# A change to a kernel

A Trainium2 kernel in Tile. Each change is traced through the code before it is run; then its result is given, and at the end why.

## The inputs

From the reference program:

~~~python
D_MODEL = 2048
BATCH = 1
SEQ = 256
DEPTH = 2
ALPHA = (2.0 * DEPTH) ** 0.25
BETA = (8.0 * DEPTH) ** -0.25
LN_EPS = 1e-5
HEAD_DIM = 64
N_HEADS = D_MODEL // HEAD_DIM
N_KV = N_HEADS // 8
GROUP = N_HEADS // N_KV
WINDOW = 128
BLOCK = 128
QKV_DIM = (N_HEADS + 2 * N_KV) * HEAD_DIM
POOL_WINDOWS = (2, 4, 8, 16)
N_POOL_GROUPS = len(POOL_WINDOWS)
POOL_GC = D_MODEL // N_POOL_GROUPS
N_KEYS = 128
N_EXPERTS = N_KEYS * N_KEYS
PEER_HEADS = 8
PEER_TOPK = 16
PEER_DK = 128
PEER_CHUNK = 128
N_ATTN_LAYERS = (DEPTH + 1) // 2
N_POOL_LAYERS = DEPTH // 2
kernel_name = "hybrid_swa_pool_peer_deepnorm"
_drawn_inputs = setup_inputs
def setup_inputs(seed: int = 0) -> dict:
    key = jax.random.key(seed)
    ks = jax.random.split(key, 14)
    f32 = jnp.float32
    x = jax.random.normal(ks[0], (BATCH, SEQ, D_MODEL), f32)
    w_qkv = jax.random.normal(ks[1], (N_ATTN_LAYERS, D_MODEL, QKV_DIM), f32) * D_MODEL ** -0.5
    col_scale = jnp.concatenate([jnp.ones(((N_HEADS + N_KV) * HEAD_DIM,), f32),
                                 jnp.full((N_KV * HEAD_DIM,), BETA, f32)])
    w_qkv = w_qkv * col_scale
    w_o = jax.random.normal(ks[2], (N_ATTN_LAYERS, N_HEADS * HEAD_DIM, D_MODEL), f32) * (
        (N_HEADS * HEAD_DIM) ** -0.5 * BETA)
    sinks = jax.random.normal(ks[3], (N_ATTN_LAYERS, N_HEADS), f32) * 0.5
    pool_w = jax.random.normal(ks[4], (N_POOL_LAYERS, N_POOL_GROUPS, POOL_GC, POOL_GC), f32) * (
        POOL_GC ** -0.5 * BETA)
    pool_scale = 1.0 + 0.02 * jax.random.normal(ks[5], (N_POOL_LAYERS, D_MODEL), f32)
    ln_gain = 1.0 + 0.02 * jax.random.normal(ks[6], (DEPTH, 2, D_MODEL), f32)
    ln_bias = 0.02 * jax.random.normal(ks[7], (DEPTH, 2, D_MODEL), f32)
    peer_w_query = jax.random.normal(ks[8], (DEPTH, D_MODEL, PEER_HEADS * 2 * PEER_DK), f32) * D_MODEL ** -0.5
    peer_sub_keys = jax.random.normal(ks[9], (DEPTH, PEER_HEADS, 2, N_KEYS, PEER_DK), f32) * PEER_DK ** -0.5
    peer_u = jax.random.normal(ks[10], (DEPTH, N_EXPERTS, D_MODEL), f32) * D_MODEL ** -0.5
    peer_v = jax.random.normal(ks[11], (DEPTH, N_EXPERTS, D_MODEL), f32) * (PEER_HEADS ** -0.5 * BETA)
    return {"x": x, "attn_w_qkv": w_qkv, "attn_w_o": w_o, "attn_sinks": sinks,
            "pool_w": pool_w, "pool_scale": pool_scale, "ln_gain": ln_gain, "ln_bias": ln_bias,
            "peer_w_query": peer_w_query, "peer_sub_keys": peer_sub_keys,
            "peer_u": peer_u, "peer_v": peer_v}
def setup_inputs(seed=0):
    import zlib
    import numpy as np
    out = dict(_drawn_inputs(seed))
    spreads = {}
    factors = {'attn_sinks': 6.853, 'pool_scale': 18.957}
    for name, (base, spread) in spreads.items():
        noise = np.random.default_rng([zlib.crc32(name.encode()), seed]).standard_normal(out[name].shape)
        drawn = base * np.exp(spread * noise) if base else spread * noise
        out[name] = __import__('jax').numpy.asarray(drawn.astype(out[name].dtype))
    for name, factor in factors.items():
        out[name] = (out[name] * factor).astype(out[name].dtype)
    return out
~~~

## The kernel

This version passes the check below. Parts that the changes do not touch are left out, as marked.

~~~python
import math
from contextlib import ExitStack
import numpy as np
import concourse.bass as bass
import concourse.tile as tile
from concourse import mybir
from concourse._compat import with_exitstack
F32 = mybir.dt.float32
BF = mybir.dt.bfloat16
F32R = mybir.dt.float32r
I32 = mybir.dt.int32
U32 = mybir.dt.uint32
AF = mybir.ActivationFunctionType
OP = mybir.AluOpType
AX = mybir.AxisListType
PSUM = bass.MemoryType.PSUM
D = 2048
T = 256
NCH = D // 128
HD = 64
NH = 32
NKV = 4
KEYS = 128
PH = 8
TOPK = 16
SLOTS = PH * TOPK
WINDOWS = (2, 4, 8, 16)
ALPHA = 4.0 ** 0.25
# ... lines 29 to 46 stand in the diff
    c = np.zeros((128, C_END), np.float32)
    p = np.arange(128)[:, None]
    f = np.arange(128)[None, :]
    c[:, C_ID:C_ID + 128] = p == f
    c[:, C_IO:C_IO + 128] = f
    c[:, C_PI] = np.arange(128)
    c[:, C_I16:C_I16 + 16] = np.arange(16)[None, :]
    dist = p + 128 - np.arange(256)[None, :]
    c[:, C_ND:C_ND + 256] = np.where((dist >= 0) & (dist < 128), -dist, -1e30)
    src = np.arange(256)[:, None]
    t = np.arange(256)[None, :]
    for g, w in enumerate(WINDOWS):
        cnt = np.minimum(t + 1, w)
        m = np.where((src <= t) & (src > t - w), 1.0 / cnt, 0.0) - (src == t)
# ... lines 61 to 63 left out
def rows(ap, n, offset=0):
    return bass.AP(tensor=ap.tensor, offset=ap.offset + offset, ap=[[0, 128], [1, n]])
@with_exitstack
def trunk(ctx: ExitStack, tc: tile.TileContext, I, out):
    nc = tc.nc
    sync, act, dve, pool, pe = nc.sync, nc.scalar, nc.vector, nc.gpsimd, nc.tensor
    cst = ctx.enter_context(tc.tile_pool(name="cst", bufs=1))
# ... lines 71 to 80 stand in the diff
        v = arena[0][:, off_kb * 256:off_kb * 256 + n]
# ... lines 82 to 97 stand in the diff
        w_count[0] += 1
        return carve(8 * k, 4, 512)
    ident = cst.tile([128, 128], F32, name="ident")
# ... lines 101 to 114 stand in the diff
        return t.rearrange("p a b -> p (a b)")
    def ln_stats():
        return [sm.tile([128, 4, 6], F32, name=f"st{c}", tag=f"st{c}") for c in range(2)]
    def layer_norm(st, gb, after=None):
        mv = sm.tile([128, 2, 2], F32, name="mv", tag="mv")
        for c in range(2):
            dve.bn_aggr(mv[:, c, :], st[c])
        v = sm.tile([128, 2], F32, name="v", tag="lnv")
        dve.tensor_scalar(v, mv[:, :, 1], EPS, None, op0=OP.add)
        r = sm.tile([128, 2], F32, name="r", tag="lnr")
        act.activation(r, v, AF.Sqrt)
        dve.reciprocal(r, r)
        q = sm.tile([128, 2], F32, name="q", tag="lnq")
        dve.tensor_tensor(q, r, r, op=OP.mult)
        dve.tensor_tensor(q, q, v, op=OP.mult)
# ... lines 130 to 159 stand in the diff
            pt = ps_g(2, T)
# ... lines 161 to 167 stand in the diff
        eng.tensor_tensor(lo, raw, hi.bitcast(F32), op=OP.subtract)
        return hi, lo
    def part(pair, *sl):
        return pair[0][sl], pair[1][sl]
    def matmul3(o, a, b, start, stop):
        pe.matmul(o, a[0], b[0], start=start, stop=False, skip_group_check=True)
        pe.matmul(o, a[0], b[1], start=False, stop=False, skip_group_check=True)
        pe.matmul(o, a[1], b[0], start=False, stop=stop, skip_group_check=True)
    def attention(fr):
        order = [("wqkv", g, p) for g in range(5) for p in range(8)] + [("wo", k, p) for k in range(4) for p in range(8)]
        loaded, parts = [], []
# ... lines 179 to 217 stand in the diff
            if True:
                p, i = divmod(d, 4)
                s, e = d == 0, d == NCH - 1
                w = next_w(d // 2)
                xc = part(xs[p], slice(None), i)
                for j in range(2):
                    matmul3(pk[:, j, :], part(w, slice(None), d % 2, slice(j * 128, (j + 1) * 128)), xc,
                            s and j == 0, e)
                for c in range(2):
                    matmul3(pv[:, c, :], part(xs[p], slice(None), i, slice(c * 128, (c + 1) * 128)),
                            part(w, slice(None), d % 2, slice(256, 512)), s and c == 0, e)
        for j in range(2):
            act.copy(kT[0:64, 2 * j, :], pk[0:64, j, :])
            act.copy(kT[64:128, 2 * j + 1, :], pk[64:128, j, :])
        act.copy(vt, pv)
        for j in range(2):
            sync.dma_start(kT[64:128, 2 * j, :], kT[0:64, 2 * j, :])
            sync.dma_start(kT[0:64, 2 * j + 1, :], kT[64:128, 2 * j + 1, :])
        def attend(G, qT):
            S = [fr.tile([128, 8, 128 * (n + 1)], F32, name=f"s{n}", tag=f"s{n}") for n in range(2)]
            hold = {}
            def score(n, m0):
                nk = 128 * (n + 1)
                per = 512 // nk
                pq = [ps_s(per, nk) for _ in range(2)]
                for r in range(2):
                    for m in range(per):
                        pe.matmul(pq[r][:, m, :], qT[64 * r:64 * r + 64, m0 + m, n * 128:(n + 1) * 128],
                                  kT[64 * r:64 * r + 64, G, :nk], start=True, stop=True)
                for m in range(per):
                    for r in range(2):
                        h = 2 * (m0 + m) + r
                        dve.scalar_tensor_tensor(S[n][:, h, :], nd[:, 256 - nk:], 8.0 * SLOPES[8 * G + h],
                                                 pq[r][:, m, :], op0=OP.mult, op1=OP.add)
            def soft(n):
                s = S[n]
                mx, nm, den, se = (sm.tile([128, 8], F32, name=k, tag=k, bufs=2) for k in ("mx", "nm", "den", "se"))
                dve.tensor_reduce(mx, s, axis=AX.X, op=OP.max)
                dve.tensor_tensor(mx, mx, sink8[:, 8 * G:8 * G + 8], op=OP.max)
                dve.tensor_scalar(nm, mx, -0.125, None, op0=OP.mult)
                dve.tensor_tensor(se, sink[:, 8 * G:8 * G + 8], nm, op=OP.add)
                for h in range(8):
                    act.activation(s[:, h, :], s[:, h, :], AF.Exp, bias=nm[:, h:h + 1], scale=0.125,
# ... lines 261 to 263 left out
            def norm(n):
                den, se = hold["den", n]
                dve.tensor_tensor(den, den, se, op=OP.add)
                dve.reciprocal(den, den)
                for h in range(8):
                    dve.tensor_scalar(S[n][:, h, :], S[n][:, h, :], den[:, h:h + 1], None, op0=OP.mult)
            def blocks(n, h0):
                nb = n + 1
                return [(h0 + k // nb, k % nb) for k in range(4)]
            def turn(n, h0):
# ... lines 274 to 280 stand in the diff
            def value(n, h0):
                if h0 == 0:
                    hold["po", n] = ps_g(4, 128)
                po = hold["po", n]
                for k, (h, b) in enumerate(blocks(n, h0)):
                    m, r = divmod(h, 2)
                    pe.matmul(po[64 * r:64 * r + 64, m, :], vt[:, b, G * HD:(G + 1) * HD], hold[n, h0][:, k, :],
                              start=b == 0, stop=b == n)
                if h0 + 4 // (n + 1) == 8:
                    cols = (slice(None), slice(4 * G, 4 * G + 4), slice(n * 128, (n + 1) * 128))
                    hi = oT[0][cols]
                    act.copy(hi, po)
                    dve.tensor_tensor(oT[1][cols], po, hi.bitcast(F32), op=OP.subtract)
            return [
                [(score, 0, 0)], [(soft, 0), (score, 1, 0)], [(score, 1, 2)], [(soft, 1)], [],
                [(norm, 0)], [], [(turn, 0, 0)], [(turn, 0, 4), (norm, 1)], [(value, 0, 0)],
# ... lines 297 to 299 left out
        def step(todo, n=1):
            for _ in range(min(n, len(todo))):
                for f, *args in todo.pop(0):
                    f(*args)
        todo = []
        for G in range(NKV):
            pq = [ps_m(2, T) for _ in range(2)]
            for d in range(NCH):
                w = next_w(8 + 8 * G + d // 2)
                xc = part(xs[d // 4], slice(None), d % 4)
                for m in range(4):
# ... lines 311 to 322 stand in the diff
                if k == 0 and d == 12:
                    step(todo, 16)
                w = next_w(40 + 8 * k + d // 2)
                for c in range(2):
# ... lines 327 to 376 stand in the diff
            return [sm.tile([128, SLOTS], dt, name=f"{name}{c}", tag=f"{name}{c}") for c in range(2)]
        gate, hg = pair("gate"), pair("hg")
# ... lines 379 to 385 stand in the diff
            t = gp.tile([128, width], F32, name="gt", tag="g")
            pool.indirect_dma_start(out=t, out_offset=None, in_=tab,
                                    in_offset=bass.IndirectOffsetOnAxis(ap=ei[c][:, s:s + 1], axis=0))
            return t
        queue = [("u", c, s) for c in range(2) for s in range(32)]
        queue += [("u", c, s) for c in range(2) for s in range(32, SLOTS)]
        n_u = len(queue)
        queue += [("v", c, s) for c in range(2) for s in range(SLOTS)]
        routed = [0]
        issued = []
        used = [0]
        acc = [None]
        def issue(limit=None):
            while len(issued) < min(routed[0], used[0] + AHEAD):
                kind, c, s = queue[len(issued)]
                issued.append(gather(ut, GU, c, s) if kind == "u" else gather(vt, GV, c, s))
        def gathers(upto):
            while used[0] < min(upto, routed[0]):
                n = used[0]
                issue()
# ... lines 406 to 425 stand in the diff
            for b, k, src, scr in items:
                dve.max_index(k[:, 0:8], b[:, 0:8], src)
            for b, k, src, scr in items:
                dve.match_replace(scr, b[:, 0:8], src, NEG)
            for b, k, src, scr in items:
# ... lines 431 to 452 stand in the diff
            oh = [carve(120 + 4 * c, 4 * TOPK, TOPK).rearrange("p (m k) s -> p m k s", m=4) for c in both]
            for c in both:
                top16([(sv[c][:, m, :], si[c][:, m, :], sc[c][:, m, :], s2[c][:, m, :]) for m in range(4)])
                v = sv[c].rearrange("p (u w) k -> p u w k", w=2)
                for u in range(2):
                    dve.tensor_tensor(cand[c][:, u], v[:, u, 0, :, None].to_broadcast([128, TOPK, TOPK]),
                                      v[:, u, 1, None, :].to_broadcast([128, TOPK, TOPK]), op=OP.add)
                dve.tensor_copy(sif[c], si[c].rearrange("p (u w) k -> p w u k", w=2))
                more(QMID)
            for c in both:
                best = bests[c][:, 2 * G:2 * G + 2, :]
                top16([(best[:, u, :], pos[c][:, u, :], flat(cand[c][:, u]), c2[c][:, u, :]) for u in range(2)])
            wide = [128, 4, TOPK, TOPK]
            for c in both:
                dve.tensor_scalar(ab[c][:, 0], pos[c], 4, None, op0=OP.logical_shift_right)
# ... lines 468 to 479 stand in the diff
                                  op=OP.add)
                dve.scalar_tensor_tensor(ei[c][:, hs], ij[c][:, 0, hs], float(KEYS), ij[c][:, 1, hs], op0=OP.mult,
                                         op1=OP.add)
            routed[0] = 64 if G == 0 else 64 if G < 3 else len(queue)
            issue()
        def gates(c):
            g = gate[c].rearrange("p (h k) -> p h k", h=PH)
            dve.tensor_tensor(g, bests[c], bests[c][:, :, 0:1].to_broadcast([128, PH, TOPK]), op=OP.subtract)
            act.activation(g, g, AF.Exp)
            den = small((PH,), "gden")
# ... lines 490 to 508 stand in the diff
            for p in range(4):
                w = w_slot()
                sync.dma_start(flat(w), I["wq"][l, G, :, p * 2048:(p + 1) * 2048])
                if G == 0 and p == 3:
                    sync.dma_start(flat(keys), I["keysT"][l])
                for i in range(4):
                    d = 4 * p + i
# ... lines 516 to 554 stand in the diff
        def ext_b(t0, oj):
            pm = ps_m(4, 128)
            for u in range(4):
# ... lines 558 to 653 stand in the diff
    def pack(w):
        k, n = w.shape
        return w.reshape(k // 128, 128, n // 512, 512).transpose(2, 1, 0, 3).reshape(n // 512, 128, -1)
    xs = a["x"][0]
    w = a["attn_w_qkv"][0]
    r = {
        "consts": shape_constants(),
        "x": xs,
        "xT": xs.T.reshape(NCH, 128, T).transpose(1, 0, 2).reshape(128, -1),
        "wqkv": pack(np.concatenate([w[:, D:], w[:, :D]], axis=1)),
# ... lines 664 to 667 left out
        "ln_gain": a["ln_gain"],
        "ln_bias": a["ln_bias"],
# ... lines 670 to 672 left out
    for l in range(2):
        u, v = a["peer_u"][l], a["peer_v"][l]
        r[f"ug{l}"] = u[:, :GU]
        r[f"ud{l}"] = u[:, GU:].reshape(128, 128, NDU, 128).transpose(0, 3, 2, 1).reshape(128, 128, -1)
        r[f"vg{l}"] = v[:, :GV]
        r[f"vd{l}"] = v[:, GV:]
    return {k: np.ascontiguousarray(v) for k, v in r.items()}
def kernel(**inputs):
# ... lines 681 to 684 left out
    I = {k: nc.dram_tensor(f"in_{k}", v.shape, mybir.dt.from_np(v.dtype), kind="ExternalInput").ap()
         for k, v in arrays.items()}
    out = nc.dram_tensor("out_x", (T, D), F32, kind="ExternalOutput").ap()
    with tile.TileContext(nc) as tc:
        trunk(tc, I, out)
    r = run_bass_kernel_spmd(nc, [{f"in_{k}": v for k, v in arrays.items()}], core_ids=[0])
    return r.results[0]["out_x"].reshape(1, T, D)
~~~

## The check

Each version is built for the chip and then run in the instruction-level simulator with its race detector on. The run must end, and the outputs must be finite and agree with the reference within bounds. A version can fail by a data race, a semaphore race, a deadlock, NaN or inf, wrong values, a read of memory that it has not written, or a refusal by the build. The simulator fills memory that was never written with NaN and refuses most reads of bytes that still belong to an earlier tile. Tile gives a tile its slot at its first write; tiles of one tag take their slots in the order in which the code first writes them, while other ready work may be reordered; a deadlock over slots is found when the kernel is built. The race detector takes semaphore waits and drains, with what follows from them, as order. Queue order serves between TensorE's matmuls and transposes, except in the row-tile case below; on another engine it does not order a compute instruction's write after an earlier compute instruction's read, whatever the distance. It also counts as data races, when nothing orders them, two engines on one PSUM bank and 32-partition quadrant, reads included; two matmuls from different row tiles of one tiling mode into one bank and quadrant; and two Pool instructions in which different Q7 cores both read or both write the same 16 partitions, the cores being counted from each operand's start partition. A wait on an engine's compute instruction covers its earlier compute instructions. Most reads of SBUF or PSUM bytes last written under another tensor's name are refused, padding included.

## Change 1, to the kernel above

~~~diff
--- before.py
+++ after.py
@@ -29,18 +29,27 @@
 EPS = 1e-5
 NEG = -3.0e38
 SLOPES = [float(np.float32(2.0 ** (-8.0 * (h + 1) / NH))) for h in range(NH)]
-GU = 1024
-GV = 1024
+GX = 512
+GU = GX
+GV = GX
 NDU = (D - GU) // 128
 NDV = D - GV
-GBUFS = 4
+GBUFS = 7
+SLOT = 512
 NW = 8
-NPF = 8
-QGATHER = 4
-QMID = 3
-AHEAD = 3
-ULATE = 40
-VEARLY = 40
+QGATHER = 0
+QMID = 0
+AHEAD = 6
+RAWS = 6
+PRE = 10
+LEAD = 3
+ULATE = 0
+HOT_AHEAD = 3
+EXT_AHEAD = 2
+EXT_LEAD = 4
+CATCH = 2
+HOT_A = "PDD"
+HOT_B = "D"
 C_ID, C_IO, C_PI, C_I16, C_ND, C_WB = 0, 128, 256, 257, 273, 529
 C_END = C_WB + 4 * 384
 def shape_constants():
@@ -71,10 +80,20 @@
     state = ctx.enter_context(tc.tile_pool(name="state", bufs=1))
     sm = ctx.enter_context(tc.tile_pool(name="sm", bufs=1))
     gp = ctx.enter_context(tc.tile_pool(name="gp", bufs=GBUFS))
-    blk = ctx.enter_context(tc.tile_pool(name="blk", bufs=4))
+    blk = ctx.enter_context(tc.tile_pool(name="blk", bufs=2))
+    dd = ctx.enter_context(tc.tile_pool(name="dd", bufs=1))
+    xrp = ctx.enter_context(tc.tile_pool(name="xrp", bufs=1))
+    dram = ctx.enter_context(tc.tile_pool(name="dram", bufs=1, space=bass.MemoryType.DRAM))
     ps = ctx.enter_context(tc.tile_pool(name="ps", bufs=2, space=PSUM))
     ctx.enter_context(tc.manual_schedule())
-    x = [state.tile([128, D], F32, name=f"x{c}") for c in range(2)]
+    xg = [state.tile([128, GX], F32, name=f"xg{c}") for c in range(2)]
+    xr = [None, None]
+    x_dram = dram.tile([2, 128, D - GX], F32, name="x_dram")
+    def xr_tiles():
+        for c in range(2):
+            xr[c] = xrp.tile([128, D - GX], F32, name=f"xr{c}", tag=f"xr{c}")
+    def X(c, lo, hi):
+        return xg[c][:, lo:hi] if hi <= GX else xr[c][:, lo - GX:hi - GX]
     arena = [None]
     def carve(off_kb, *shape):
         n = int(np.prod(shape))
@@ -82,16 +101,16 @@
         if len(shape) == 2:
             v = v.rearrange("p (a b) -> p a b", a=shape[0])
         return v
-    def new_xT():
-        return state.tile([128, NCH, T], F32, name="xT", tag="xT")
     def ps_g(*shape):
         return ps.tile([128, *shape], F32, name="psg", tag="g", bufs=2)
     def ps_m(*shape):
         return ps.tile([128, *shape], F32, name="psm", tag="m", bufs=4)
     def ps_s(*shape):
         return ps.tile([128, *shape], F32, name="pss", tag="s", bufs=2)
-    def blk_tile(*shape):
-        return blk.tile([128, *shape], F32, name="blk", tag="b")
+    def d_tile(k, *shape, dt=F32):
+        return dd.tile([128, *shape], dt, name=f"d{k}", tag=f"d{k}")
+    def g_tile(*shape):
+        return gp.tile([128, *shape], F32, name="gt", tag="g")
     w_count = [0]
     def w_slot():
         k = w_count[0] % NW
@@ -101,14 +120,12 @@
     iota = cst.tile([128, 128], F32, name="iota")
     pidx = cst.tile([128, 1], F32, name="pidx")
     npidx = cst.tile([128, 1], F32, name="npidx")
-    iota16 = cst.tile([128, 16], F32, name="iota16")
     identb = cst.tile([128, 128], BF, name="identb")
     def load_consts():
         C = I["consts"]
         act.dma_start(ident, C[:, C_ID:C_ID + 128])
         act.dma_start(iota, C[:, C_IO:C_IO + 128])
         act.dma_start(pidx, C[:, C_PI:C_PI + 1])
-        act.dma_start(iota16, C[:, C_I16:C_I16 + 16])
         dve.tensor_copy(identb, ident)
         dve.tensor_scalar(npidx, pidx, -1.0, None, op0=OP.mult)
     def flat(t):
@@ -130,30 +147,29 @@
         dve.tensor_scalar(q, q, -0.5, 1.5, op0=OP.mult, op1=OP.add)
         dve.tensor_tensor(r, r, q, op=OP.mult)
         for k in range(4):
-            sl = slice(k * 512, (k + 1) * 512)
             g_t, b_t = gb(k)
             for c in range(2):
-                xs = x[c][:, sl]
+                xs = X(c, k * 512, (k + 1) * 512)
                 dve.scalar_tensor_tensor(xs, xs, mv[:, c, 0:1], g_t, op0=OP.subtract, op1=OP.mult)
                 dve.scalar_tensor_tensor(xs, xs, r[:, c:c + 1], b_t, op0=OP.mult, op1=OP.add)
             if after:
                 after(k)
-    def gb_loader(l, s, alloc=None):
+    def gb_loader(l, s):
         tiles = {}
         def load(k):
-            gb = alloc() if alloc else blk_tile(2, 512)
+            gb = [g_tile(512) for _ in range(2)]
             o = ((l * 2 + s) * D) + k * 512
-            sync.dma_start(gb[:, 0, :], rows(I["ln_gain"], 512, o))
-            sync.dma_start(gb[:, 1, :], rows(I["ln_bias"], 512, o))
+            sync.dma_start(gb[0], rows(I["ln_gain"], 512, o))
+            sync.dma_start(gb[1], rows(I["ln_bias"], 512, o))
             tiles[k] = gb
         def get(k):
             if k not in tiles:
                 load(k)
-            return tiles[k][:, 0, :], tiles[k][:, 1, :]
+            return tiles[k]
         get.load = load
         return get
-    def residual(c, cols, other):
-        xs = x[c][:, cols]
+    def residual(c, lo, hi, other):
+        xs = X(c, lo, hi)
         dve.scalar_tensor_tensor(xs, xs, ALPHA, other, op0=OP.mult, op1=OP.add)
     def transpose_cols(xT, k):
         for h in range(2):
@@ -161,7 +177,7 @@
             for i in range(2):
                 d = 4 * k + 2 * h + i
                 for c in range(2):
-                    pe.transpose(pt[:, i, c * 128:(c + 1) * 128], x[c][:, d * 128:(d + 1) * 128], ident)
+                    pe.transpose(pt[:, i, c * 128:(c + 1) * 128], X(c, d * 128, (d + 1) * 128), ident)
             act.copy(xT[:, 4 * k + 2 * h:4 * k + 2 * h + 2, :], pt)
     def split(raw, hi, lo, eng):
         act.copy(hi, raw)
@@ -179,39 +195,40 @@
         def load_w(upto):
             while len(loaded) < min(upto, len(order)):
                 name, g, p = order[len(loaded)]
-                raw = blk_tile(2, 512)
+                raw = fr.tile([128, 2, 512], F32, name="wr", tag="wr", bufs=3)
                 sync.dma_start(flat(raw), I[name][g, :, p * 1024:(p + 1) * 1024])
                 loaded.append(raw)
         def split_w(upto):
             load_w(upto)
             while len(parts) < min(upto, len(order)):
                 k = len(parts)
-                hi = fr.tile([128, 2, 512], F32R, name="wh", tag="wh", bufs=5)
-                lo = fr.tile([128, 2, 512], F32R, name="wl", tag="wl", bufs=5)
+                hi = fr.tile([128, 2, 512], F32R, name="wh", tag="wh", bufs=4)
+                lo = fr.tile([128, 2, 512], F32R, name="wl", tag="wl", bufs=4)
                 parts.append(split(loaded[k], hi, lo, pool if k % 2 else dve))
-                load_w(len(parts) + 3)
+                load_w(len(parts) + 2)
         def next_w(n):
-            split_w(n + 4)
+            split_w(n + 3)
             return parts[n]
         xs = []
         for p in range(4):
-            raw = gp.tile([128, 4, T], F32, name="xr", tag="g")
+            raw = d_tile(p, 4, T)
             sync.dma_start(flat(raw), I["xT"][:, p * 1024:(p + 1) * 1024])
             load_w(p + 1)
             xh, xl = (fr.tile([128, 4, T], F32R, name=f"x{k}{p}") for k in "hl")
             xs.append(split(raw, xh, xl, dve))
             split_w(p + 1)
         load_consts()
-        misc = fr.tile([128, 256 + 2 * NH], F32, name="misc")
+        misc = d_tile(4, 256 + 2 * NH)
         nd, sink, sink8 = misc[:, :256], misc[:, 256:256 + NH], misc[:, 256 + NH:256 + 2 * NH]
         act.dma_start(nd, I["consts"][:, C_ND:C_ND + 256])
         act.dma_start(sink, rows(I["sinks"], NH))
         for c in range(2):
-            act.dma_start(x[c], I["x"][c * 128:(c + 1) * 128, :])
+            act.dma_start(xg[c], I["x"][c * 128:(c + 1) * 128, :GX])
+            act.dma_start(xr[c], I["x"][c * 128:(c + 1) * 128, GX:])
         dve.tensor_scalar(sink8, sink, 8.0, None, op0=OP.mult)
         oT = tuple(fr.tile([128, NCH, T], F32R, name=f"o{k}") for k in "hl")
-        kT = gp.tile([128, NKV, T], F32, name="kT", tag="g")
-        vt = gp.tile([128, 2, NKV * HD], F32, name="vt", tag="g")
+        kT = d_tile(0, NKV, T)
+        vt = d_tile(1, 2, NKV * HD)
         pk = ps_m(2, T)
         pv = ps_m(2, T)
         for d in range(NCH):
@@ -274,7 +291,7 @@
                 pp = ps_s(512)
                 for k, (h, b) in enumerate(blocks(n, h0)):
                     pe.transpose(pp[:, k * 128:(k + 1) * 128], S[n][:, h, b * 128:(b + 1) * 128], ident)
-                pT = fr.tile([128, 4, 128], F32, name="pT", tag="pT", bufs=2)
+                pT = g_tile(4, 128)
                 hold["n"] = hold.get("n", 0) + 1
                 (act.copy if hold["n"] % 2 else dve.tensor_copy)(flat(pT), pp)
                 hold[n, h0] = pT
@@ -311,12 +328,12 @@
                     matmul3(pq[m // 2][:, m % 2, :], part(w, slice(None), d % 2, slice(m * 128, (m + 1) * 128)), xc,
                             d == 0 and m % 2 == 0, d == NCH - 1)
                 step(todo)
-            qT = gp.tile([128, 4, T], F32, name="qT", tag="g")
+            qT = d_tile(2 + G % 2, 4, T)
             for h in range(2):
                 act.copy(qT[:, 2 * h:2 * h + 2, :], pq[h])
             todo = attend(G, qT)
         st = ln_stats()
-        gb = gb_loader(0, 0, lambda: gp.tile([128, 2, 512], F32, name="gb", tag="g"))
+        gb = gb_loader(0, 0)
         for k in range(4):
             py = [ps_m(512) for _ in range(2)]
             for d in range(NCH):
@@ -327,50 +344,46 @@
                     matmul3(py[c], part(oT, slice(None), d, slice(c * 128, (c + 1) * 128)), part(w, slice(None), d % 2),
                             d == 0, d == NCH - 1)
                 step(todo)
-            gb.load(k)
             for c in range(2):
-                sl = slice(k * 512, (k + 1) * 512)
-                residual(c, sl, py[c])
-                dve.bn_stats(st[c][:, k, :], x[c][:, sl])
-        x1T = new_xT()
-        layer_norm(st, gb, after=lambda k: transpose_cols(x1T, k))
-        return x1T
-    def pooling():
-        x1T = new_xT()
+                residual(c, k * 512, (k + 1) * 512, py[c])
+                dve.bn_stats(st[c][:, k, :], X(c, k * 512, (k + 1) * 512))
+        gb.load(0)
+        gb.load(1)
+        return lambda x1T: layer_norm(st, gb, after=lambda k: transpose_cols(x1T, k))
+    def pooling(x1T):
         ws = []
         for g in range(4):
             w = w_slot()
             sync.dma_start(flat(w), I["wpool"][g])
             ws.append(w)
-        wb = carve(64, 4, 384)
+        wb = carve(80, 4, 384)
         sync.dma_start(flat(wb), I["consts"][:, C_WB:C_END])
-        scs = carve(70, 4, 512)
+        scs = carve(86, 4, 512)
         sync.dma_start(flat(scs), rows(I["pool_scale"], D))
         gb = gb_loader(1, 0)
         st = ln_stats()
         for g in range(4):
-            mix = carve(78 + 4 * (g % 2), 4, T)
+            mix = carve(94 + 4 * (g % 2), 4, T)
             for h in range(2):
                 pm = ps_s(2, T)
                 for i in range(2):
                     d = 4 * g + 2 * h + i
-                    pe.matmul(pm[:, i, :], x[0][:, d * 128:(d + 1) * 128], wb[:, g, :256], start=True, stop=False,
+                    pe.matmul(pm[:, i, :], X(0, d * 128, (d + 1) * 128), wb[:, g, :256], start=True, stop=False,
                               skip_group_check=True)
-                    pe.matmul(pm[:, i, 128:], x[1][:, d * 128:(d + 1) * 128], wb[:, g, 256:], start=False,
+                    pe.matmul(pm[:, i, 128:], X(1, d * 128, (d + 1) * 128), wb[:, g, 256:], start=False,
                               stop=True, skip_group_check=True)
                 act.copy(mix[:, 2 * h:2 * h + 2, :], pm)
-            gb.load(g)
             for c in range(2):
                 py = ps_m(512)
                 for i in range(4):
                     pe.matmul(py, mix[:, i, c * 128:(c + 1) * 128], ws[g][:, i, :], start=i == 0, stop=i == 3)
-                sl = slice(g * 512, (g + 1) * 512)
-                y = carve(86 + 2 * c, 512)
+                y = carve(102 + 2 * c, 512)
                 dve.tensor_tensor(y, py, scs[:, g, :], op=OP.mult)
-                residual(c, sl, y)
-                dve.bn_stats(st[c][:, g, :], x[c][:, sl])
+                residual(c, g * 512, (g + 1) * 512, y)
+                dve.bn_stats(st[c][:, g, :], X(c, g * 512, (g + 1) * 512))
+        gb.load(0)
+        gb.load(1)
         layer_norm(st, gb, after=lambda k: transpose_cols(x1T, k))
-        return x1T
     def peer(l, x1T):
         ut, vt = I[f"ug{l}"], I[f"vg{l}"]
         def pair(name, dt=F32):
@@ -379,7 +392,8 @@
         ij = [sm.tile([128, 2, SLOTS], F32, name=f"ij{c}", tag=f"ij{c}") for c in range(2)]
         bests = [h.rearrange("p (h k) -> p h k", h=PH) for h in pair("best")]
         jb, ei = pair("jb", BF), pair("ei", I32)
-        iT, jT, hT, aT = (sm.tile([128, T], F32, name=n, tag=n) for n in ("iT", "jT", "hT", "aT"))
+        iT, jT, hT = (sm.tile([128, T], F32, name=n, tag=n) for n in ("iT", "jT", "hT"))
+        aT = hT
         def small(shape, name, dt=F32, bufs=2):
             return sm.tile([128, *shape], dt, name=name, tag=name, bufs=bufs)
         def gather(tab, width, c, s):
@@ -406,20 +420,23 @@
                 kind, c, s = queue[n]
                 t = issued[n]
                 if kind == "u":
-                    dve.scalar_tensor_tensor(t, t, 1.0, x[c][:, :GU], op0=OP.mult, op1=OP.mult,
+                    dve.scalar_tensor_tensor(t, t, 1.0, xg[c][:, :GU], op0=OP.mult, op1=OP.mult,
                                              accum_out=hg[c][:, s:s + 1])
                 else:
-                    a = acc[0][:, c, s % 2, :]
+                    if s == 0:
+                        two = d_tile(c, 2, GV)
+                        acc[0][c] = [two[:, 0], two[:, 1]]
+                    a = acc[0][c][s % 2]
                     w = gate[c][:, s:s + 1]
                     if s == 0:
-                        act.activation(a, x[c][:, :GV], AF.Copy, scale=ALPHA)
+                        act.activation(a, xg[c][:, :GV], AF.Copy, scale=ALPHA)
                     if s == 1:
                         dve.tensor_scalar(a, t, w, None, op0=OP.mult)
                     else:
                         dve.scalar_tensor_tensor(a, t, w, a, op0=OP.mult, op1=OP.add)
                 used[0] = n + 1
             issue()
-        keys = carve(96, 16, KEYS)
+        keys = carve(92, 16, KEYS)
         def top16(items):
             for b, k, src, scr in items:
                 dve.max(b[:, 0:8], src)
@@ -431,22 +448,26 @@
                 dve.max(b[:, 8:16], scr)
             for b, k, src, scr in items:
                 dve.max_index(k[:, 8:16], b[:, 8:16], scr)
-        def route(G, q2):
+        def route_scores(G, q2):
+            sc = [ps_s(4, KEYS) for c in range(2)]
+            for c in range(2):
+                for m in range(4):
+                    pe.matmul(sc[c][:, m, :], q2[:, m, c * 128:(c + 1) * 128], keys[:, 4 * G + m, :], start=True,
+                              stop=True)
+            return sc
+        def route(G, sc):
             both = range(2)
             def more(n):
                 gathers(used[0] + n)
             hs = slice(2 * G * TOPK, (2 * G + 2) * TOPK)
-            sc = [ps_s(4, KEYS) for c in both]
-            for c in both:
-                for m in range(4):
-                    pe.matmul(sc[c][:, m, :], q2[:, m, c * 128:(c + 1) * 128], keys[:, 4 * G + m, :], start=True,
-                              stop=True)
-            sv = [small((4, TOPK), f"sv{c}", bufs=1) for c in both]
-            si = [small((4, TOPK), f"si{c}", U32, bufs=1) for c in both]
-            sif = [small((2, 2, TOPK), f"sif{c}", bufs=1) for c in both]
-            pos = [small((2, TOPK), f"pos{c}", U32, bufs=1) for c in both]
-            ab = [small((2, 2, TOPK), f"ab{c}", U32, bufs=1) for c in both]
-            abf = [small((4, TOPK), f"abf{c}", bufs=1) for c in both]
+            r = [[arena[0][:, 108 * 256 + (6 * c + k) * 64:108 * 256 + (6 * c + k + 1) * 64] for k in range(6)]
+                 for c in both]
+            sv = [r[c][0].rearrange("p (m k) -> p m k", m=4) for c in both]
+            si = [r[c][1].bitcast(U32).rearrange("p (m k) -> p m k", m=4) for c in both]
+            sif = [r[c][2].rearrange("p (w u k) -> p w u k", w=2, u=2) for c in both]
+            pos = [r[c][3][:, :2 * TOPK].bitcast(U32).rearrange("p (u k) -> p u k", u=2) for c in both]
+            ab = [r[c][4].bitcast(U32).rearrange("p (w u k) -> p w u k", w=2, u=2) for c in both]
+            abf = [r[c][5].rearrange("p (m k) -> p m k", m=4) for c in both]
             s2 = [carve(112 + 2 * c, 4, KEYS) for c in both]
             cand = [carve(116 + 2 * c, 2 * TOPK, TOPK).rearrange("p (u a) b -> p u a b", u=2) for c in both]
             c2 = [s2[c].rearrange("p (u a) b -> p u (a b)", u=2) for c in both]
@@ -468,12 +489,10 @@
                 dve.tensor_scalar(ab[c][:, 1], pos[c], 15, None, op0=OP.bitwise_and)
                 dve.tensor_copy(abf[c], ab[c].rearrange("p w u k -> p (w u) k"))
                 dve.tensor_tensor(oh[c], abf[c][:, :, :, None].to_broadcast(wide),
-                                  iota16[:, None, None, :].to_broadcast(wide), op=OP.is_equal)
-                issue()
-                pool.tensor_tensor(oh[c], oh[c],
-                                   sif[c].rearrange("p w u s -> p (w u) s")[:, :, None, :].to_broadcast(wide),
-                                   op=OP.mult)
-                more(1)
+                                  iota[:, None, None, :TOPK].to_broadcast(wide), op=OP.is_equal)
+                dve.tensor_tensor(oh[c], oh[c],
+                                  sif[c].rearrange("p w u s -> p (w u) s")[:, :, None, :].to_broadcast(wide),
+                                  op=OP.mult)
             more(QGATHER)
             for c in both:
                 dve.tensor_reduce(ij[c][:, :, hs], oh[c].rearrange("p (w u) k s -> p w (u k) s", w=2), axis=AX.X,
@@ -490,19 +509,52 @@
             dve.tensor_reduce(den, g, axis=AX.X, op=OP.add)
             dve.reciprocal(den, den)
             dve.tensor_tensor(g, g, den[:, :, None].to_broadcast([128, PH, TOPK]), op=OP.mult)
-        u_blocks = {}
-        def u_load(i):
-            t = carve(64 + 4 * i, NDU, 128) if i < NPF else blk_tile(NDU, 128)
-            sync.dma_start(flat(t), I[f"ud{l}"][i])
-            u_blocks[i] = t
-        def u_block(i):
-            if i not in u_blocks:
-                u_load(i)
-            t = u_blocks.pop(i)
+        class Pieces:
+            def __init__(self, sources):
+                self.src, self.raw, self.parts = sources, [], []
+            def load(self, upto):
+                while len(self.raw) < min(upto, len(self.src)):
+                    k = len(self.raw)
+                    ap, n = self.src[k]
+                    t = raws[k % 2][:, k // 2 % 3, :n]
+                    sync.dma_start(t, ap)
+                    self.raw.append(t)
+            def split(self, upto, eng):
+                self.load(upto)
+                while len(self.parts) < min(upto, len(self.src)):
+                    k = len(self.parts)
+                    n = self.src[k][1]
+                    hi, lo = (blk.tile([128, SLOT], F32R, name=q, tag=q, bufs=3)[:, :n] for q in ("hi", "lo"))
+                    self.parts.append(split(self.raw[k], hi, lo, eng))
+                    self.load(k + RAWS)
+            def get(self, k, eng=dve):
+                self.split(k + LEAD, eng)
+                return self.parts[k]
+        raws = []
+        def raw_tiles():
+            raws[:] = [xrp.tile([128, 3, SLOT], F32, name=f"raw{c}", tag=f"xr{c}") for c in range(2)]
+        u_cut = [(o, 4) for o in range(0, NDU, 4)]
+        u_pieces = Pieces([(I[f"ud{l}"][i, :, o * 128:(o + n) * 128], n * 128) for i in range(128) for o, n in u_cut])
+        xd = []
+        def split_x():
+            for k in range(0, NDU, 2):
+                n = min(2, NDU - k)
+                t = d_tile(k // 2, 2, 2, T, dt=F32R)
+                src = x1T[:, GU // 128 + k:GU // 128 + k + n, :]
+                split(src, t[:, 0, :n], t[:, 1, :n], dve)
+                xd.extend((t[:, 0, j], t[:, 1, j]) for j in range(n))
+        def u_block(i, eng=dve):
             ph = ps_m(T)
-            for d in range(NDU):
-                pe.matmul(ph, t[:, d, :], x1T[:, GU // 128 + d, :], start=d == 0, stop=d == NDU - 1)
+            for j, (o, n) in enumerate(u_cut):
+                w = u_pieces.get(len(u_cut) * i + j, eng)
+                for d in range(n):
+                    matmul3(ph, part(w, slice(None), slice(d * 128, (d + 1) * 128)), xd[o + d],
+                            o + d == 0, o + d == NDU - 1)
             act.copy(HA[:, i, :], ph)
+        for c in range(2):
+            sync.dma_start(x_dram[c], xr[c])
+        split_x()
+        raw_tiles()
         prev = None
         for G in range(4):
             pq = [ps_m(2, T) for _ in range(2)]
@@ -516,39 +568,37 @@
                     for m in range(4):
                         pe.matmul(pq[m // 2][:, m % 2, :], w[:, i, m * 128:(m + 1) * 128], x1T[:, d, :],
                                   start=d == 0 and m % 2 == 0, stop=d == NCH - 1, skip_group_check=True)
-            q2 = carve(104 + 4 * (G % 2), 4, T)
+            q2 = carve(100 + 4 * (G % 2), 4, T)
             for h in range(2):
                 act.copy(q2[:, 2 * h:2 * h + 2, :], pq[h])
             if G > 0:
-                route(G - 1, prev)
+                route(G - 1, route_scores(G - 1, prev))
             prev = q2
-        for i in range(NPF):
-            u_load(i)
-        u_block(0)
-        route(3, prev)
-        u_block(1)
+        sc = route_scores(3, prev)
+        for i in range(PRE):
+            u_block(i, pool)
+        route(3, sc)
         for c in range(2):
             dve.tensor_copy(jb[c], ij[c][:, 1, :])
         n0 = used[0]
         todo = n_u - n0 - ULATE
-        for i in range(2, 128):
+        for i in range(PRE, 128):
             u_block(i)
-            if i == 10:
+            if i == PRE + 8:
                 for c in range(2):
                     gates(c)
                     for src, dst in ((ij[c][:, 0, :], iT), (ij[c][:, 1, :], jT)):
                         pt = ps_g(128)
                         pe.transpose(pt, src, ident)
                         act.copy(dst[:, c * 128:(c + 1) * 128], pt)
-            gathers(n0 + todo * (i - 1) // 126)
-        oj_buf = blk_tile(2, 512).rearrange("p n (u k) -> p n u k", u=4)
+            gathers(n0 + todo * (i + 1 - PRE) // (128 - PRE))
         def ext_a(t0):
             c, tt = divmod(t0, 128)
             pj = ps_s(4, 128)
             for u in range(4):
                 pe.matmul(pj[:, u, :], identb[:, tt + u:tt + u + 1].to_broadcast([128, 128]), jb[c],
                           start=True, stop=True)
-            oj = oj_buf[:, (t0 // 4) % 2]
+            oj = blk.tile([128, 4, 128], F32, name="oj", tag="hi", bufs=3)
             act.activation(oj, pj, AF.Abs, bias=npidx)
             act.activation(oj, oj, AF.Relu, bias=1.0, scale=-1.0)
             return oj
@@ -558,96 +608,141 @@
                 pe.matmul(pm[:, u, :], oj[:, u, :], HA[:, :, t0 + u], start=True, stop=True)
             for u in range(4):
                 t = t0 + u
-                jk = small((128,), "jk", bufs=1)
+                jk = small((128,), "jk", BF, bufs=4)
                 dve.scalar_tensor_tensor(jk, iota, iT[:, t:t + 1], pm[:, u, :], op0=OP.is_equal, op1=OP.mult,
                                          accum_out=hT[:, t:t + 1])
-        def weights(c):
-            cs = slice(c * 128, (c + 1) * 128)
+        def activate(c):
             pt = ps_g(128)
-            pe.transpose(pt, hT[:, cs], ident)
+            pe.transpose(pt, hT[:, c * 128:(c + 1) * 128], ident)
             dve.tensor_tensor(hg[c], hg[c], pt, op=OP.add)
             act.activation(hg[c], hg[c], AF.Gelu)
+        def weights(c):
             dve.tensor_tensor(gate[c], gate[c], hg[c], op=OP.mult)
             pt = ps_g(128)
             pe.transpose(pt, gate[c], ident)
-            act.copy(aT[:, cs], pt)
+            act.copy(aT[:, c * 128:(c + 1) * 128], pt)
         def v_start():
-            acc[0] = state.tile([128, 2, 2, GV], F32, name="acc", tag="xT")
+            acc[0] = [None, None]
         def hot(t0):
-            o = blk_tile(8, 128)
+            k = t0 // 4 % 6
+            if k < 3:
+                o = d_tile(2 + k, 8, 128)
+                oj, oi = o[:, :4], o[:, 4:]
+            else:
+                oj, oi = g_tile(4, 128), g_tile(4, 128)
             cols = [128, 4, 128]
             rep = iota[:, None, :].to_broadcast(cols)
-            dve.tensor_tensor(o[:, 4:], rep, iT[:, t0:t0 + 4, None].to_broadcast(cols), op=OP.is_equal)
-            pool.tensor_tensor(o[:, 4:], o[:, 4:], aT[:, t0:t0 + 4, None].to_broadcast(cols), op=OP.mult)
-            dve.tensor_tensor(o[:, :4], rep, jT[:, t0:t0 + 4, None].to_broadcast(cols), op=OP.is_equal)
-            return o
-        def build(o):
+            who = (HOT_A if t0 < 128 else HOT_B)
+            who = who[t0 // 4 % len(who)]
+            if who == "A":
+                for u in range(4):
+                    later.append((act.activation, oj[:, u], iota, AF.Abs, jT[:, t0 + u:t0 + u + 1], -1.0))
+                later.append((act.activation, oj, oj, AF.Relu, 1.0, -1.0))
+            elif who == "P":
+                for u in range(4):
+                    later.append((pool.tensor_scalar, oj[:, u], iota, jT[:, t0 + u:t0 + u + 1], None, OP.is_equal))
+            dve.tensor_tensor(oi, rep, iT[:, t0:t0 + 4, None].to_broadcast(cols), op=OP.is_equal)
+            pool.tensor_tensor(oi, oi, aT[:, t0:t0 + 4, None].to_broadcast(cols), op=OP.mult)
+            if who == "D":
+                dve.tensor_tensor(oj, rep, jT[:, t0:t0 + 4, None].to_broadcast(cols), op=OP.is_equal)
+            return oj, oi
+        later = []
+        def catch_up(n):
+            for _ in range(min(n, len(later))):
+                f, *args = later.pop(0)
+                f(*args)
+        def build(oj, oi):
             pa = ps_g(4, 128)
             for u in range(4):
-                pe.matmul(pa[:, u, :], o[:, u, :], o[:, 4 + u, :], start=True, stop=True)
+                pe.matmul(pa[:, u, :], oj[:, u, :], oi[:, u, :], start=True, stop=True)
             return pa
         def place(t0, pa):
             act.copy(HA[:, :, t0:t0 + 4].rearrange("p i t -> p t i"), pa)
         n0 = used[0]
-        oj = ext_a(0)
-        for t0 in range(0, 128, 4):
-            nxt = ext_a(t0 + 4)
-            ext_b(t0, oj)
-            oj = nxt
-            gathers(n0 + ULATE * (t0 + 4) // 128)
+        half, n_grp = 128 // 4, T // 4
+        ojs = [ext_a(4 * k) for k in range(EXT_AHEAD)]
+        ext_n = [0]
+        def ext():
+            k = ext_n[0]
+            if k == n_grp:
+                return
+            if k + EXT_AHEAD < n_grp:
+                ojs.append(ext_a(4 * (k + EXT_AHEAD)))
+            ext_b(4 * k, ojs.pop(0))
+            ext_n[0] = k + 1
+        for k in range(half):
+            ext()
+            gathers(n0 + ULATE * (k + 1) // half)
         v_start()
+        ext()
+        activate(0)
+        ext()
         weights(0)
-        o = [hot(0), hot(4)]
+        for _ in range(EXT_LEAD - 2):
+            ext()
+        o = [hot(4 * k) for k in range(HOT_AHEAD)]
+        catch_up(len(later))
         pa = None
-        n0 = used[0]
-        for k, t0 in enumerate(range(0, T, 4)):
-            for e in ((t0,) if t0 < 116 else (116, 120, 124) if t0 == 116 else ()):
-                nxt = ext_a(e + 132) if e + 132 < T else None
-                ext_b(e + 128, oj)
-                oj = nxt
-            if t0 == 116:
+        done_at = half - EXT_LEAD
+        for k in range(n_grp):
+            ext()
+            if k == done_at:
+                activate(1)
+            if k == done_at + 1:
                 weights(1)
             done = pa
-            pa = build(o.pop(0))
-            issue()
-            if t0 + 8 < T:
-                o.append(hot(t0 + 8))
+            pa = build(*o.pop(0))
             if done is not None:
-                place(t0 - 4, done)
-            gathers(n0 + VEARLY * (k + 1) // 64)
+                place(4 * (k - 1), done)
+            if k + HOT_AHEAD < n_grp:
+                o.append(hot(4 * (k + HOT_AHEAD)))
+            catch_up(CATCH)
         place(T - 4, pa)
-        pieces = [(o, min(512, NDV - o)) for o in range(0, NDV, 512)]
-        pf = [[ps_m(n) for o, n in pieces] for c in range(2)]
+        n_cut = NDV // 512
+        v_pieces = Pieces([(I[f"vd{l}"][i * 128:(i + 1) * 128, j * 512:(j + 1) * 512], 512) for i in range(128)
+                           for j in range(n_cut)])
+        pf = [[ps_m(512), ps_m(512), ps_s(512)] for c in range(2)]
+        raw_tiles()
+        ahl = d_tile(5, 2, 2, T, dt=F32R)
+        def a_split(i):
+            return split(HA[:, i, :], ahl[:, i % 2, 0], ahl[:, i % 2, 1], dve)
         n0 = used[0]
         todo = len(queue) - n0
+        a_cur = a_split(0)
         for i in range(128):
-            vb = blk_tile(NDV)
-            sync.dma_start(vb, I[f"vd{l}"][i * 128:(i + 1) * 128, :])
-            for c in range(2):
-                for k, (o, n) in enumerate(pieces):
-                    pe.matmul(pf[c][k], HA[:, i, c * 128:(c + 1) * 128], vb[:, o:o + n], start=i == 0, stop=i == 127)
+            a_nxt = a_split(i + 1) if i < 127 else None
+            for j in range(n_cut):
+                w = v_pieces.get(n_cut * i + j)
+                for c in range(2):
+                    matmul3(pf[c][j], part(a_cur, slice(None), slice(c * 128, (c + 1) * 128)), w, i == 0, i == 127)
+            a_cur = a_nxt
             gathers(n0 + todo * (i + 1) // 128)
+        xr_tiles()
+        for c in range(2):
+            sync.dma_start(xr[c], x_dram[c])
         gb = gb_loader(l, 1)
-        for k in range(4):
-            gb.load(k)
+        gb.load(0)
+        gb.load(1)
         st = ln_stats()
         for c in range(2):
-            for k, (o, n) in enumerate(pieces):
-                residual(c, slice(GV + o, GV + o + n), pf[c][k])
-            dve.tensor_tensor(x[c][:, :GV], acc[0][:, c, 0, :], acc[0][:, c, 1, :], op=OP.add)
+            for j in range(n_cut):
+                residual(c, GV + 512 * j, GV + 512 * j + 512, pf[c][j])
+            dve.tensor_tensor(xg[c][:, :GV], acc[0][c][0], acc[0][c][1], op=OP.add)
             for k in range(4):
-                dve.bn_stats(st[c][:, k, :], x[c][:, k * 512:(k + 1) * 512])
+                dve.bn_stats(st[c][:, k, :], X(c, k * 512, (k + 1) * 512))
         def store(k):
             for c in range(2):
-                sl = slice(k * 512, (k + 1) * 512)
-                act.dma_start(out[c * 128:(c + 1) * 128, sl], x[c][:, sl])
+                act.dma_start(out[c * 128:(c + 1) * 128, k * 512:(k + 1) * 512], X(c, k * 512, (k + 1) * 512))
         layer_norm(st, gb, after=store if l == 1 else None)
     with tc.tile_pool(name="fr", bufs=1) as fr:
-        x1T = attention(fr)
+        xr_tiles()
+        norm = attention(fr)
     HA = ctx.enter_context(tc.tile_pool(name="big", bufs=1)).tile([128, 128, T], F32, name="HA")
     arena[0] = HA.rearrange("p i t -> p (i t)")
+    x1T = carve(64, NCH, T)
+    norm(x1T)
     peer(0, x1T)
-    x1T = pooling()
+    pooling(x1T)
     peer(1, x1T)
 def lay_out(inputs):
     a = {k: np.asarray(v) for k, v in inputs.items()}
~~~

### Trace

1. The diff, in order.
 - Constants: GX=GU=GV=512, GBUFS=7, AHEAD=6, QGATHER=QMID=ULATE=0, PRE=10, HOT_AHEAD=3, CATCH=2. NDU=12, NDV=1536.
 - Pools: `blk` carries hi/lo, `dd` has tags d0..d5, `xrp` has xr0/xr1, `x_dram` is DRAM. `x` is split into xg and xr.
 - `blk_tile` is replaced by `d_tile` and `g_tile`; iota16 is gone.
 - LayerNorm gain/bias goes to two g tiles. Attention uses `wr`, wh/wl bufs 4, d0..d4, and pT in tag g.
 - x1T moves to arena KB 64..80. Pooling carves move to 80..106.
 - peer: aT=hT; acc in d0/d1; keys at 92; q2 at 100/104; route scratch at 108.
 - `Pieces` streams ud/vd through raws (tags xr0/xr1). xd lives in d0..d5. PRE blocks run before route(3).
 - ext uses tag hi. hot uses d2..d4 or two g tiles, with deferred `later` work. The hot loop loses its `issue()` and `gathers` calls.
 - The V pass uses ps_m x4 and ps_s x2, and ahl in d5. xr is then reloaded.

2. Does SBUF fit? HA 131072. cst 512+512+32+32+256=1344. state 4096. gp 7*2048=14336. blk 2*3*2048=12288. dd 6*4096=24576. xrp 2*6144=12288. sm: st 192, mv 32, ln 96, softmax 256, gate/hg 2048, ij 2048, best 1024, jb 512, ei 1024, iT/jT/hT 3072, gden 64, jk 1024, in all 11392. The total is 211392 against about 208 KiB, so about 1,400 bytes remain on the printed tiles. Before HA, fr holds wr 12288, wh/wl 32768, x 32768, o 32768 and s 12288, in all 122880, below HA. Both phases fit.

3. Do arena carves overlap? Weights 0..64, x1T 64..80, keys 92..100, q2 100..108, route rows 108..111 (12*64 floats = 3 KB), s2 112..116, cand 116..120, oh 120..128. They are disjoint. u_block(i) writes KB i: 0..9 in the PRE blocks, over used weight slots. At i=64 it covers x1T, but blocks read `xd`, copied earlier by `split_x`. route(3) is issued before block 10. Pooling: wb 80..86, scs 86..94, mix 94..102, y 102..106. Clear.

4. Does `Pieces` starve its slots? get(0) makes parts 0,1,2 in bufs=3. get(1) makes part 3, which needs part 0's slot; its matmuls were issued before. At piece 383 no new part is made. Raw slot: load(k+6) stops at index k+5, so slot k%6 is refilled only after split k has read it. At k=0 the raws are 0..5, distinct. xr is stored to x_dram before raw_tiles is first written, and the later reads of X use the tiles written by the reload. Closed.

5. PSUM: route_scores(3) holds both s banks over PRE blocks; `u_block` asks only for tag m, so nothing there needs s. ext_a's pj uses s after route(3). pf takes 4 m and 2 s, as tags m and s have. Total 2+4+2=8 banks. Clear.

6. ext order: EXT_AHEAD=2 plus the new one gives 3 oj in tag hi, bufs=3, and each is popped by ext_b before the fourth. Before the hot loop ext has run 32+1+1+2=36 groups; at k=27 it reaches 64. activate(1) is at k=28, weights(1) at k=29 before hot(128) at k=29. aT=hT: weights(0) overwrites columns 0:128 after activate(0) transposed them. place(4(k-1)) writes columns already read. Closed.

7. Tag g in the peer. The last U trip i=127 calls `gathers(n0 + todo * 118 // 118)`, which brings used to n_u=256, as ULATE=0. routed is 512 after route(3). The trailing `issue()` runs `while len(issued) < min(routed[0], used[0] + AHEAD)`, so len(issued)=262. Six V gathers have written six g tiles. Their only readers are the `kind == "v"` branch of gathers.

8. Does any call consume them before the hot loop ends? In the `half` loop, `gathers(n0 + ULATE * (k+1) // half)` is gathers(256): no trip, and issue() adds nothing. The hot loop prints only ext, activate, weights, build, place, hot and catch_up; its `gathers` line was removed. The first consuming call is in the V loop after `place(T - 4, pa)`. So all six slots stay held throughout the hot loop, leaving 7-6=1.

9. First hot trips: hot(0), hot(4), hot(8) have k=0,1,2 and take d2,d3,d4; the catch-up drains P work of hot(0). At loop k=0, hot(12) has t0//4%6=3, so `oj, oi = g_tile(4, 128), g_tile(4, 128)`. who = "PDD"[3%3] = P. oj's writes go into `later`; oi is written at once by DVE and takes the seventh slot. `catch_up(2)` then writes oj[:, 0] on Pool: an eighth live tile. Slots are taken at first write, so merely creating oj reserved nothing.

10. Who could free a slot? oi is read last by build at k=3, which also reads oj. The six gather tiles are read by V accumulation, coded after all 64 builds. Pooled U tiles are already released and account for the free one only. Could Tile pull the V reads forward? The accumulators of s=0 are `d_tile(c, 2, GV)` in d0/d1, free of xd by then, but the kernel runs under `manual_schedule`, and on DVE those reads follow the hot instructions. They follow hot(16), which also needs two g tiles. The wait for oj therefore depends on instructions behind the build it feeds. This is a cycle on every schedule of layer 0.

11. Other tag g users: gb.load(0) and gb.load(1) hold four; get(2) makes six, get(3) needs released ones from k=0. Fine. Remaining risk: jk in BF with an fp32 `accum_out`; the accumulator itself is fp32 hT, and the Trainium skill describes the accumulator as a separate output, so no narrow sum is kept. Pool reads only SBUF in hot and in the splits of raws, in keeping with the Trainium skill's PSUM rule that GpSimd has no access.

12. Weighing: space, arena, ring and PSUM counts close. The slot count in tag g does not: six prefetched V gathers plus two hot tiles need eight of seven slots, and no printed line consumes a gather in between. The forecast is a deadlock over slots found at build.

Verdict before the run: it deadlocks (chance of passing: 5 in 100).

### Result

The version deadlocked.

~~~text
DeadlockException: Deadlock detected!
Tile gt_12353 (needed by I-12357, InstTensorScalarPtr from kernel.py::653) is waiting for a slot of tag 'g' of pool 'gp' (bufs=7); all of that tag's slots are held by gt_11411, gt_11466, gt_11471, gt_11518, gt_11523, gt_11528, gt_12354.
If the tiles on a line above must be live at the same time, raise bufs= for their tag or give some of them another tag.
  line 783, in kernel: with tile.TileContext(nc) as tc:
~~~

## Trying a fix

Steps 7 to 10 found this fault. The holders gt_11411 to gt_11528 are the six V gathers, gt_12354 is the oi of hot(12), and gt_12353 is its oj, deferred to `catch_up`. The V gathers must not be issued before the last build.

~~~diff
--- before.py
+++ after.py
@@ -500,5 +500,5 @@
                 dve.scalar_tensor_tensor(ei[c][:, hs], ij[c][:, 0, hs], float(KEYS), ij[c][:, 1, hs], op0=OP.mult,
                                          op1=OP.add)
-            routed[0] = 64 if G == 0 else 64 if G < 3 else len(queue)
+            routed[0] = 64 if G < 3 else n_u
             issue()
         def gates(c):
@@ -699,4 +699,6 @@
             catch_up(CATCH)
         place(T - 4, pa)
+        routed[0] = len(queue)
+        issue()
         n_cut = NDV // 512
         v_pieces = Pieces([(I[f"vd{l}"][i * 128:(i + 1) * 128, j * 512:(j + 1) * 512], 512) for i in range(128)
~~~

With `routed` at 256, `issue()` stops after the U gathers, whose tiles are all read before the hot loop. Hot groups 3, 4 and 5 then hold at most six of seven slots of tag g, and each reuse waits on an earlier build. The V loop still consumes all 256 V gathers, since `routed` becomes 512 first. No space is added. The risk left is a fault in the V pass or layer 1 that the deadlock hid. Chance of passing: 83 in 100.

The patched version passed the check.

The pass confirms that the build orders both layers and that the outputs hold with no V gather issued before the last `build`; the patched version was not run on a chip. The patch cures the fault. "The V gathers must not be issued before the last build" is too strong: the hot pairs hold at most six of seven slots, so one prefetched V gather would fit. Given up is the overlap of six V gathers with the hot loop.

## Why change 1 failed

The deciding rule is that a tile takes its slot at its first write, which the check's text states; that a holder keeps its slot until its readers have run is how that rule and the message are read together here. Before the change the hot tiles came from `blk_tile`, in tag `b`, so prefetched gathers in tag `g` could not starve them, and the hot loop read gathers through its own `gathers` line.

On a chip. The build stops while the instructions are being ordered, so no program exists and nothing reaches a chip.

The trace in hindsight. The trace reached the real cause. Step 7 decided it with the count of issued against used gathers, and steps 8 and 9 carried it to the exact pair of tiles. Step 10 leaned on how `manual_schedule` orders DVE work, which no printed line states; the result bears it out. The deadlock confirmed the slot count. The patched version, which keeps the space total of step 2, the carves of step 3, the `Pieces` ring and the BF `jk`, then passed the whole check with them in place.

To carry over. When a prefetch queue and new work share one tag, count the tiles prefetched but not yet read at the point where the new work starts, and find the line that reads them; if `manual_schedule` keeps it behind that work, the prefetched tiles plus the new live tiles must fit in `bufs`.
